# A change to a kernel

A Trainium2 kernel in raw Bass. Each change is traced through the code before it is run; then its result is given, and at the end why.

## The inputs

From the reference program:

~~~python
D_MODEL = 1024
BATCH = 1
SEQ = 512
DEPTH = 2
HEAD_DIM = 64
N_Q_HEADS = 12
N_KV_HEADS_A = 4
N_MEM_HEADS = 4
N_MEM = 256
MIX_WIDTH = (N_Q_HEADS + N_MEM_HEADS) * HEAD_DIM
W_IN_A = (N_Q_HEADS + 2 * N_KV_HEADS_A + N_MEM_HEADS) * HEAD_DIM
W_IN_B = (3 * N_Q_HEADS + N_MEM_HEADS) * HEAD_DIM
WINDOW = 128
BLOCK = 128
GRID_W = 64
NA_ROWS_MAX = 8
NA_COLS = 16
D_FF = -(-8 * D_MODEL // (3 * 256)) * 256
N_LAYERS_A = (DEPTH + 1) // 2
N_LAYERS_B = DEPTH // 2
EPS = 1e-6
NEG_INF = -1e30
N_META = 16
D_CONV = 512
CONV_A_WIDTH = 3
DN_HEADS = 4
DN_HEAD_DIM = 128
DN_DIM = DN_HEADS * DN_HEAD_DIM
DN_CONV_WIDTH = 4
DN_CHUNK = 64
D_MIX = D_CONV + DN_DIM
IN_DIM = 3 * D_CONV + 4 * DN_DIM + 2 * DN_HEADS
SWA_HEADS = 16
SWA_KV_HEADS = 4
SWA_HEAD_DIM = 64
SWA_WINDOW = 128
SWA_BLOCK = 128
D_FF_2 = 2816
FFN_CONV_WIDTH = 3
N_EVEN = (DEPTH + 1) // 2
N_ODD = DEPTH // 2
_drawn_inputs = setup_inputs
def setup_inputs(seed=0):
    out = dict(first_inputs(seed))
    for name, value in second_inputs(seed + 1).items():
        if name != "x":
            out[name + "_2"] = value
    return out
def setup_inputs(seed=0):
    import zlib
    import numpy as np
    out = dict(_drawn_inputs(seed))
    spreads = {}
    factors = {'norm_mix': 3.776,
     'norm_mem': 8.0,
     'sink_a': 78.351,
     'dn_norm_w_2': 3.446,
     'swa_q_norm_w_2': 8.0,
     'swa_k_norm_w_2': 8.0,
     'swa_sinks_2': 8.0}
    for name, (base, spread) in spreads.items():
        noise = np.random.default_rng([zlib.crc32(name.encode()), seed]).standard_normal(out[name].shape)
        drawn = base * np.exp(spread * noise) if base else spread * noise
        out[name] = __import__('jax').numpy.asarray(drawn.astype(out[name].dtype))
    for name, factor in factors.items():
        out[name] = (out[name] * factor).astype(out[name].dtype)
    return out
~~~

## The kernel

This version passes the check below. Parts that the changes do not touch are left out, as marked.

~~~python
import math
from contextlib import ExitStack, contextmanager
import concourse.bass as bass
from concourse import mybir
P = 128
D = 1024
DT = D // P
META = 16
SEQ = 512
TOK = META + SEQ
HALF = TOK // 2
MEM = 256
HD = 64
FF_T = 2816 // P
FF_G = 2
FF_J = FF_T // FF_G
UP, DOWN = DT, FF_J
EPS = 1e-6
NEG = -1e30
RING = 2
# ... lines 21 to 27 left out
DN_H = 4
LEVELS = 7
# ... lines 30 to 38 left out
        self.h, self.to, self.pre, self.post = h, to, pre, post
        self.nf, self.nv = nf, nv
        self.nt, self.blocks, self.bias, self.sink = nt, blocks, bias, sink
        self.qt, self.kt, self.group, self.y = qt, kt, group, y
# ... lines 43 to 47 left out
def plan():
# ... lines 49 to 55 left out
    def add(kind, **kw):
# ... lines 57 to 71 left out
    def tail(gain, blk, layer, conv, following):
        up = norm(gain, blk)
        add("out", blk=blk, y2=conv and layer == 0, post=up, to=1 - side[0])
        slabs(DT, UP)
        side[0] = 1 - side[0]
        add("ffn", blk=blk, layer=layer, conv=conv, pre=up, post=following and norm(*following), to=side[0])
        for _ in range(FF_G):
            slabs(2 * FF_J, UP)
            slabs(DT, DOWN)
        c["ffn"] += 1
# ... lines 82 to 95 left out
        s_blocks.append(dict(q=META + P * b, nq=P, keys=[(KEY_STEP * (b - 1), P + KEY_STEP)],
                             chunks=[(0, P, b - 1), (KEY_STEP, P, b), (P, META, 4)], bias="band"))
# ... lines 98 to 114 left out
    tail(7, 2, 0, True, (8, 2))
    proj(10, 2, 2)
    out[-1].what = "qk"
    out[-1].queries = ()
    c["tn"] += 10
    att(nt=8, blocks=s_blocks, bias="band", sink=1, qt=0, kt=8, group=4, y=0, layer=3)
    tail(9, 2, 1, True, None)
    return out, kinds
CHUNKS = [(0, META)] + [(META + P * b, P) for b in range(4)]
# ... lines 124 to 135 stand in the diff
            for c in range(len(CHUNKS)):
                for i, name in enumerate(names):
                    at[part, engine, c, name] = c * len(names) + i + 1
    seen = dict(pe=0, dve=0, act=0, pool=0)
    for c in range(len(CHUNKS)):
        for s in levels_of(c):
            last = s == levels_of(c)[-1]
            for engine, names in (("pe", ["z", "xz"] if last else ["z", "xx", "xz"]),
                                  ("dve", ["xt"] if last else ["x", "xt"]), ("act", ["z"]), ("pool", ["am"])):
# ... lines 145 to 148 left out
def build(nc, d):
# ... lines 150 to 154 left out
    with ctx:
        def sb(name, shape, dt=f32):
            return ctx.enter_context(nc.sbuf_tensor(name, shape, dt))
        def sem(name):
            return ctx.enter_context(nc.semaphore(name))
# ... lines 160 to 164 left out
        ident, ones, halves, tri = (cst[:, i * P:(i + 1) * P] for i in range(4))
# ... lines 166 to 178 left out
        rows = sb("rows", [P, 12 + 16 + 8])
# ... lines 180 to 188 left out
        def region(name, words):
            at = nc.sbuf_base
# ... lines 191 to 203 left out
        small = region("small", 13664)
        h_at, wide_at = [0, WIDE], [2 * DT * TOK, 0]
        h_hi, h_lo, act_hi, act_lo, qk, val, y_sb = [], [], [], [], [], [], []
# ... lines 207 to 217 left out
        qkv = big("qkv", [P, 12, TOK], f32, wide_at[0])
# ... lines 219 to 228 left out
        k_hi, k_lo = (small(n, [P, 2, 4 * KEY_STEP], f32r) for n in ("k_hi", "k_lo"))
        v_st = small("v_st", [P, 2, 5, P])
        sq = small("sq", [P, 2, TOK], f32, 7400)
        root = small("root", [P, 2, TOK])
        normed_o = small("normed_o", [P, 2, TOK])
        gated = small("gated", [P, TOK], f32, 4096)
        prod = small("prod", [P, TOK])
        padded = small("padded", [P, 2, 3 + TOK])
        rstd_sq = small("rstd_sq", [P, TOK], f32, 10600)
# ... lines 238 to 261 stand in the diff
        def bank(k):
            return ps[:, k * BANK:(k + 1) * BANK]
        def chunks(blk):
            return {0: [(0, 0, MEM)], 1: [(0, META, SEQ)], 2: [(0, 0, HALF), (BANK, HALF, HALF)]}[blk]
        def acc(s, blk):
# ... lines 267 to 274 left out
        def quad(k, n):
            return ps[:, k * BANK:k * BANK + DN_H * n].rearrange("p (h n) -> p h n", h=DN_H)
# ... lines 277 to 280 left out
        mem_loaded, cst_loaded, loaded = sem("mem_loaded"), sem("cst_loaded"), sem("loaded")
        raw_full = [sem(f"raw_full{s}") for s in range(RING)]
        hi_done, lo_done, pe_done = sem("hi_done"), sem("lo_done"), sem("pe_done")
        acc_free = [sem(f"acc_free{s}") for s in range(RING)]
        f_root, f_mean, f_rstd, col_done = (sem(n) for n in ("f_root", "f_mean", "f_rstd", "col_done"))
        sq_ready, sq_added, ssq_done, ln_ready, rstd_ready = (
            sem(n) for n in ("sq_ready", "sq_added", "ssq_done", "ln_ready", "rstd_ready"))
        h_hi_ready, h_ready = sem("h_hi_ready"), sem("h_ready")
        hi_staged, qk_staged, v_staged, s_done, max_ready, p_ready = (
            sem(n) for n in ("hi_staged", "qk_staged", "v_staged", "s_done", "max_ready", "p_ready"))
        pt_done, pv_done, inv_ready, rec_ready = (sem(n) for n in ("pt_done", "pv_done", "inv_ready", "rec_ready"))
        pt_ready = [sem(f"pt_ready{h}") for h in range(2)]
        y_moved, y_ready, y_hi_ready, y_lo_ready = (sem(n) for n in ("y_moved", "y_ready", "y_hi_ready", "y_lo_ready"))
        alibi_full, rpb_full, rpb_masked = sem("alibi_full"), sem("rpb_full"), sem("rpb_masked")
        gate_ready, silu_ready, act_hi_ready, act_ready = (
# ... lines 296 to 307 stand in the diff
        COLS = {0: [(0, P), (P, P)], 1: [(META + P * b, P) for b in range(4)],
                2: [(META + P * b, P) for b in range(4)] + [(0, META)]}
        col_bank = bank(7)[:, 300:340].rearrange("p (c n) -> p c n", n=8)
        dn_at = delta_steps()
        PIECES = 6
# ... lines 313 to 316 left out
                    body(i)
        class Chunk:
            def __init__(self, c):
                self.c, (self.t0, self.n) = c, CHUNKS[c]
                self.tok = slice(self.t0, self.t0 + self.n)
# ... lines 322 to 338 stand in the diff
                nb = len(st.blocks)
                self.b, self.slot, self.tile_slot = pos % nb, pos % 2, pos // nb
                self.c = st.blocks[self.b]
                self.nq, self.n = self.c["nq"], sum(n for _, n in self.c["keys"])
                self.tile = 2 * g + pos // nb
# ... lines 344 to 363 left out
        def _(sp):
# ... lines 365 to 371 left out
            sp.dma_start(rows[:, 0:12], d["sink_a"].partition_broadcast(P)).then_inc(loaded, 16)
            sp.dma_start(rows[:, 12:28], d["sink_b"].partition_broadcast(P)).then_inc(loaded, 16)
            sp.dma_start(rows[:, 28:36], d["dn_rows"].partition_broadcast(P)).then_inc(loaded, 16)
            sp.dma_start(w_ba[:, :, :], d["w_ba"].rearrange("(m p) t -> p m t", p=P)).then_inc(loaded, 16)
            def load_slabs(q, s, size, src, at):
                sp.wait_ge(lo_done, 2 * (2 * q + s - 1))
                sp.dma_start(raw[:, s, 0:size * P], src[at]).then_inc(raw_full[s], 16)
            at, seen = RING, {UP: RING, DOWN: 0}
            def stream(upto):
                nonlocal at
                upto = min(upto, n_slabs)
                while at < upto:
# ... lines 384 to 387 left out
                    src, first, q0 = d["slabs8" if size == UP else "slabs11"], seen[size], at // 2
# ... lines 389 to 392 left out
                    at = end
# ... lines 394 to 413 left out
            for n, st in enumerate(stages):
                if st.kind == "even":
                    stream(st.slab0)
                    sp.wait_ge(y_lo_ready, st.pair0)
                    sp.dma_start(dn_cst[:, :], d["dn_consts"]).then_inc(loaded, 16)
# ... lines 419 to 433 left out
        def _(pool):
            def split_lo(q, s, size):
                for n, (a, b) in enumerate(((0, size // 2), (size // 2, size))):
                    pool.wait_ge(hi_done, 2 * (2 * q + s) + n + 1)
                    nc.gpsimd.tensor_tensor(w_lo[:, s, a * P:b * P], raw[:, s, a * P:b * P],
                                            w_hi[:, s, a * P:b * P].bitcast(f32), ALU.subtract).then_inc(lo_done, 1)
            at = 0
            def stream(upto):
                nonlocal at
                upto = min(upto, n_slabs)
                while at < upto:
# ... lines 445 to 451 left out
                    at = end
            def prepare(st):
# ... lines 454 to 465 left out
                def stage_k(i):
                    if st.bias == "band":
                        at = i // st.group + st.kt
# ... lines 469 to 476 left out
                        nc.gpsimd.tensor_tensor(lo[:, :, 0:P], keys, hi[:, :, 0:P].bitcast(f32),
                                                ALU.subtract).then_inc(qk_staged, 1)
                        return
                    if st.bias is None:
                        src, kt = mk[:, st.layer, i, :], slice(0, MEM)
                    else:
                        src, kt = qk[st.h][:, i // st.group + st.kt, t], t
                    split(k_hi[:, i % 2, kt], k_lo[:, i % 2, kt], src, 2 * (i + st.tile0) + 2).then_inc(qk_staged, 1)
# ... lines 485 to 547 left out
            def gated_split(st):
                pool.wait_ge(ba_done, 1)
                for s in range(RING):
                    pool.wait_ge(acc_free[s], st.slab0 // 2)
                for m in range(4):
                    nc.gpsimd.tensor_copy(h_hi[st.h][:, m, :], conv_y[:, m, :]).then_inc(gated_hi, 1)
                    pool.wait_ge(gated_hi, m + 1)
                    nc.gpsimd.tensor_tensor(h_lo[st.h][:, m, :], conv_y[:, m, :], h_hi[st.h][:, m, :].bitcast(f32),
                                            ALU.subtract).then_inc(gated_lo, 1)
            def head_split(st):
                for j in range(4):
                    pool.wait_ge(head_hi, j + 1)
                    nc.gpsimd.tensor_tensor(h_lo[st.h][:, 4 + j, :], normed_o[:, j % 2, :],
# ... lines 561 to 578 stand in the diff
                if st.kind == "delta":
                    stream(st.slab0)
                    delta(st)
                if st.kind == "tn" and st.what == "head":
                    head_split(st)
                if st.kind == "proj":
                    stream(st.slab0 + st.nf + st.nv)
                if st.kind == "att":
                    nxt = stages[n + 1] if stages[n + 1].kind == "att" else None
                    before = next(t for t in reversed(stages[:n]) if t.kind in ("proj", "att"))
# ... lines 589 to 591 left out
        def _(act):
# ... lines 593 to 633 left out
            def root_mean(nm):
                act.wait_ge(ssq_done, nm.n + 1)
                if nm.dual:
# ... lines 637 to 639 left out
                    nc.scalar.activation(rstd_f[:, SEQ_T], rstd_f[:, SEQ_T], ACT.Exp, scale=-0.5).then_inc(f_root, 1)
# ... lines 641 to 644 left out
                    nc.scalar.activation(rstd[:, :], rstd[:, :], ACT.Exp, scale=-0.5).then_inc(f_rstd, 1)
# ... lines 646 to 650 left out
                nc.scalar.activation(rstd[:, t], rstd[:, t], ACT.Exp, scale=-0.5).then_inc(rstd_ready, 1)
# ... lines 652 to 767 left out
            def even(st):
# ... lines 769 to 787 left out
                act.wait_ge(ba_dve, 4)
                nc.scalar.activation(dn_s[:, 1, :, :], ba[:, :, 0:DN_H], ACT.Exp, scale=-1.0).then_inc(ba_act, 1)
                nc.scalar.activation(dn_s[:, 3, :, :], dn_s[:, 2, :, :], ACT.Exp).then_inc(ba_act, 1)
                nc.scalar.activation(ea[:, :], a_log, ACT.Exp).then_inc(ba_act, 1)
                act.wait_ge(ba_act, 2)
                nc.scalar.activation(dn_s[:, 3, :, :], dn_s[:, 3, :, :], ACT.Ln, bias=1.0).then_inc(ba_act, 1)
                for j in range(8):
                    s = j % 2
                    nc.scalar.activation(sq[:, s, :], qkv[:, j, :], ACT.Square).then_inc(tn_sq, 1)
# ... lines 797 to 803 left out
                    nc.scalar.activation(root[:, s, :], root[:, s, :], ACT.Exp, scale=-0.5).then_inc(tn_r, 1)
# ... lines 805 to 807 left out
            def heads_norm(st):
                _, _, scale = tn_segments(st)
                q0 = st.slab0 // 2
                def pair(i):
                    j = 2 * i + st.tn0
                    for s in range(RING):
                        act.wait_ge(acc_free[s], i + q0 + 1)
                        nc.scalar.activation(sq[:, s, :], qk[st.h][:, 2 * i + s, :], ACT.Square).then_inc(tn_sq, 1)
# ... lines 816 to 821 left out
                    for s in range(RING):
                        act.wait_ge(tn_rt, j + s + 1)
                        nc.scalar.activation(root[:, s, :], root[:, s, :], ACT.Exp, scale=-0.5).then_inc(tn_r, 1)
# ... lines 825 to 827 left out
            def tile_norm(st):
                buf, segs, scale = tn_segments(st)
                done = st.tn0
                for start, n, _ in segs:
                    def body(i):
# ... lines 833 to 835 left out
                        for s in range(RING):
# ... lines 837 to 840 left out
                            nc.scalar.activation(halves_of(root[:, s, :], 2), acc(2 + s, 2), ACT.Ln, scale=scale,
                                                 bias=eps_col).then_inc(tn_rt, 1)
                        for s in range(RING):
                            act.wait_ge(tn_rt, 2 * i + s + done + 1)
                            nc.scalar.activation(root[:, s, :], root[:, s, :], ACT.Exp, scale=-0.5).then_inc(tn_r, 1)
                        for s in range(RING):
# ... lines 847 to 877 stand in the diff
                elif st.kind == "proj":
                    first_pair(st)
                    if st.what == "qk":
                        heads_norm(st)
                    else:
                        split_ahead(st.slab0 // 2 + 1, (st.nf + st.nv) // 2 - 1)
                elif st.kind == "out":
                    split_and_round(st.slab0 // 2, st.post, st.to, UP, UP)
                elif st.kind == "att":
# ... lines 887 to 896 left out
        def _(pe):
# ... lines 898 to 903 left out
            def slab(q, s, blk, hi, lo, nb=UP, made=None, at=0):
                begin(q, s)
                for k in range(nb):
                    if k == nb // 2:
                        second_half(q, s)
                    if made is not None:
                        pe.wait_ge(made, at + k + 1)
# ... lines 911 to 1000 left out
            def attend(st):
# ... lines 1002 to 1016 left out
                def turn(p):
                    for h in range(2):
                        u = 2 * p.count + h
                        pe.wait_ge(p_ready, u + 1)
                        if counted(p.count):
                            pe.wait_ge(pt_ready[h], p.count)
                        for j, (col, n, _) in enumerate(p.c["chunks"]):
                            last = nc.tensor.transpose(bank(4 + h)[0:n, j * P:j * P + p.nq],
                                                       s_sb[0:p.nq, p.slot, h, 1 + col:1 + col + n],
                                                       ident[0:p.nq, 0:p.nq])
                        last.then_inc(pt_done, 1)
                def values(p):
# ... lines 1029 to 1042 left out
                    nc.tensor.transpose(out[:, P:P + p.nq],
                                        p_rec[0:p.nq, p.slot, :],
                                        ident[0:p.nq, 0:p.nq]).then_inc(pv_done, 1)
# ... lines 1046 to 1065 left out
            def ffn(st):
                hi, lo, a_hi, a_lo = h_hi[st.h], h_lo[st.h], act_hi[st.h], act_lo[st.h]
                for g in range(FF_G):
# ... lines 1069 to 1072 left out
                    for s in range(RING):
                        slab(q0 + FF_J, s, st.blk, a_hi, a_lo, nb=DOWN, made=act_ready,
                             at=st.ffn0 * FF_T + g * FF_J)
                    many(q0 + FF_J + 1, DT // 2 - 1, st.blk, a_hi, a_lo, nb=DOWN)
            def even(st):
# ... lines 1078 to 1081 left out
                pe.wait_ge(ba_dve, 2)
# ... lines 1083 to 1089 left out
                last.then_inc(ba_done, 1)
                pe.wait_ge(ba_dve, 4)
# ... lines 1092 to 1099 left out
            def tile_norm(st):
                buf, segs, _ = tn_segments(st)
# ... lines 1102 to 1111 left out
            def delta(st):
                def heads(out, lhs, rhs):
                    for h in range(DN_H):
                        last = nc.tensor.matmul(out[:, h, :], lhs(h), rhs(h), start=True, stop=True)
                    return last
                def turn(out, src, n):
                    for h in range(DN_H):
                        last = nc.tensor.transpose(out[:, h, :], src(h), ident[0:n, 0:n])
                    return last
                def first_product(k, s):
# ... lines 1122 to 1128 stand in the diff
                    else:
                        k.after(pe, "levels", "dve", ("x", s - 1))
                    heads(quad(4, n)[0:n], lambda h: a_lv[0:n, s % 2, h, 0:n], lambda h: k.x_m[0:n, h, 0:n])\
                        .then_inc(d_sem["levels", "pe"], 1)
                def second_products(k, s):
                    n = k.n
                    k.after(pe, "levels", "act", ("z", s))
                    if s != k.levels[0]:
                        k.after(pe, "levels", "dve", ("xt", s - 1))
                    if s != k.levels[-1]:
                        heads(quad(5, n)[0:n], lambda h: k.x_t[0:n, h, 0:n], lambda h: z_m[0:n, h, 0:n])\
                            .then_inc(d_sem["levels", "pe"], 1)
                    heads(quad(6, n)[0:n], lambda h: z_m[0:n, h, 0:n], lambda h: k.x_t[0:n, h, 0:n])\
                        .then_inc(d_sem["levels", "pe"], 1)
# ... lines 1143 to 1162 stand in the diff
                        heads(quad(2, P), lambda h: k_dec[0:n, h, :], lambda h: v_new[0:n, h, :]).then_inc(done, 1)
# ... lines 1164 to 1175 stand in the diff
                            .then_inc(done, 1)
# ... lines 1177 to 1185 stand in the diff
                        tail(old, i)
                    if here:
                        second_products(here, here.levels[i])
                    if new:
                        pre(new, i)
# ... lines 1191 to 1213 left out
        def _(dve):
# ... lines 1215 to 1232 left out
            def tt(*a, **kw):
                settle()
                busy[0] = True
                return nc.vector.tensor_tensor(*a, **kw)
            def ts(*a, **kw):
                settle()
                busy[0] = True
                return nc.vector.tensor_scalar(*a, **kw)
            def copy(*a, **kw):
                settle()
                busy[0] = True
                return nc.vector.tensor_copy(*a, **kw)
# ... lines 1245 to 1256 left out
            def fill(*a, **kw):
                settle()
                busy[0] = True
                return nc.vector.memset(*a, **kw)
# ... lines 1261 to 1269 left out
            def rest_of_tile(nm, src, hi, lo, k):
# ... lines 1271 to 1278 left out
                stt(lo[:, k, SEQ_T], src[:, k, SEQ_T], gain_both[:, k:k + 1], hi[:, k, SEQ_T].bitcast(f32),
                    ALU.mult, ALU.subtract).then_inc(h_ready, 1)
            def add_square(nm, k):
# ... lines 1282 to 1284 left out
                tt(sums, sums, acc(2 + n % 2, blk), ALU.add).then_inc(sq_added, 1)
                if nm.dual:
                    wait(sq_ready, n + 2)
                    tt(sq_sum_f[:, META_T], sq_sum_f[:, META_T], bank(7)[:, 0:META], ALU.add)
                    tt(sq_sum_f[:, SEQ_T], sq_sum_f[:, SEQ_T], acc(3, 1), ALU.add).then_inc(sq_added, 1)
# ... lines 1290 to 1372 left out
            def attend(st):
# ... lines 1374 to 1378 left out
                def scores(p):
# ... lines 1380 to 1395 left out
                    for h in range(2):
                        first = 3e38
                        if st.sink is not None:
                            first = neg_sinks[st.sink][0:p.nq, bass.ds(2 * p.tile + h, 1)]
# ... lines 1400 to 1440 left out
            def residual(q0, blk, nm, to):
                def add(m, i, s):
                    ended(i + q0, s)
                    xm = halves_of(x[:, m, span(blk)], blk)
# ... lines 1445 to 1455 left out
            def ffn(st):
# ... lines 1457 to 1461 left out
                for g in range(FF_G):
                    q0 = (st.slab0 + g * (2 * FF_J + DT)) // 2
                    def body(j):
                        done = j + st.ffn0 * FF_T + g * FF_J
                        ended(j + q0, 0)
                        if st.conv:
# ... lines 1468 to 1473 left out
                            stt(turned, shifted(0), w[0], turned, ALU.mult, ALU.add).then_inc(gate_ready, 1)
# ... lines 1475 to 1482 left out
                        tt(halves_of(act_lo[st.h][:, j, t], st.blk), prod_ps,
                           halves_of(act_hi[st.h][:, j, t].bitcast(f32), st.blk), ALU.subtract).then_inc(act_ready, 1)
# ... lines 1485 to 1487 left out
            def taps(out, src, w, sem_, first):
                n = len(w)
                for j in range(n):
# ... lines 1491 to 1494 left out
                    else:
                        wait(sem_, first + j)
# ... lines 1497 to 1500 left out
            def even(st):
                q0 = st.slab0 // 2
                for s in range(RING):
                    fill(padded[:, s, 0:3], 0.0).then_inc(padded_zero, 1)
                copy(w_ba_hi[:, :, :], w_ba[:, :, :]).then_inc(ba_dve, 1)
                wait(ba_dve, 1)
                tt(w_ba_lo[:, :, :], w_ba[:, :, :], w_ba_hi[:, :, :].bitcast(f32), ALU.subtract)\
                    .then_inc(ba_dve, 1)
# ... lines 1509 to 1532 left out
                fill(ba[:, :, :], 0.0).then_inc(ba_dve, 1)
                wait(ba_done, 1)
# ... lines 1535 to 1538 left out
                stt(dn_s[:, 2, :, :], dn_s[:, 0, :, :], -1.0, dn_s[:, 0, :, :], ALU.mult, ALU.min).then_inc(ba_dve, 1)
# ... lines 1540 to 1551 left out
                        .then_inc(acc_free[1], 1)
                    taps(acc(2, 2), padded[:, 0, :], [a_taps[:, j, k:k + 1] for k in range(3)], ev_in, 36 + 2 * j)
                    scaled(halves_of(conv_y[:, j, :], 2), acc(2, 2), st.pre)
                    l2_tile(2 * j + 1)
                wait(ba_act, 4)
# ... lines 1557 to 1563 stand in the diff
                    v = halves_of(conv_y[:, j, :], 2)
                    tt(v, v, acc(j % 2, 2), ALU.mult).then_inc(acc_free[j % 2], 1)
            def tile_norm(st):
                buf, segs, _ = tn_segments(st)
                done = st.tn0
# ... lines 1569 to 1590 left out
            def delta():
                def per_token(v, m):
                    return v.unsqueeze(2).to_broadcast([v.shape[0], DN_H, m])
                def all_heads(m, n):
                    return m[0:n, 0:n].unsqueeze(1).to_broadcast([n, DN_H, n])
# ... lines 1596 to 1603 stand in the diff
                        after(k, "levels", "pe", ("xx", s))
                        tt(k.x_m[k.sq4], k.x_m[k.sq4], quad(5, n)[0:n], ALU.subtract).then_inc(done, 1)
                    after(k, "levels", "pe", ("xz", s))
                    tt(k.x_t[k.sq4], k.x_t[k.sq4], quad(6, n)[0:n], ALU.subtract).then_inc(done, 1)
# ... lines 1608 to 1663 stand in the diff
                        tail(old, i)
                    if new:
                        pre(new, i)
            for n, st in enumerate(stages):
                if st.kind == "memkv":
                    memkv(st)
                elif st.kind == "proj":
# ... lines 1671 to 1677 left out
                elif st.kind == "even":
                    even(st)
                elif st.kind == "tn":
                    tile_norm(st)
                elif st.kind == "delta":
                    delta()
def constants():
# ... lines 1685 to 1691 stand in the diff
    parts.append((p >> 1 == c >> 1) & (p % 2 == 0) & (c % 2 == 1))
    dn_consts = np.concatenate([np.asarray(a, np.float32) for a in parts], axis=1)
    parts = [p == c, np.ones((P, P)), p // HD == c // HD, p <= c]
    col = np.arange(GRID)
    start = np.clip(col - 8, 0, GRID - 16)
    inside = (col[None, :] >= start[:, None]) & (col[None, :] < start[:, None] + 16)
    parts.append(zero(np.tile(inside, (2, 1))))
    prev, cur = zero(c > p), zero(c <= p)
# ... lines 1700 to 1707 left out
def kernel(x, mem, norm_mix, norm_ffn, norm_mem, norm_final, w_in_a, sink_a, w_in_b, rpb_b, w_mem_kv, w_out,
# ... lines 1709 to 1721 left out
    def ffn_slabs(up, down):
        gate, val = slabs_of(up[:, :FF_T * P]), slabs_of(up[:, FF_T * P:])
        both = np.stack([gate, val], 1).reshape(FF_G, 2 * FF_J, P, DT * P)
# ... lines 1725 to 1731 left out
    def tail(w_o, up, down):
        eight.append(slabs_of(w_o))
        both, dn = ffn_slabs(up, down)
        for g in range(FF_G):
            eight.append(both[g])
            eleven.append(dn[g])
# ... lines 1738 to 1749 left out
    consts, dn_consts, alibi = constants()
# ... lines 1751 to 1777 left out
~~~

## The check

Each version is built for the chip and then run in the instruction-level simulator with its race detector on. The run must end, and the outputs must be finite and agree with the reference within bounds. A version can fail by a data race, a semaphore race, a deadlock, NaN or inf, wrong values, a read of memory that it has not written, or a refusal by the build. The simulator fills memory that was never written with NaN and refuses most reads of bytes that still belong to an earlier tile.

## Change 1, to the kernel above

~~~diff
--- before.py
+++ after.py
@@ -124,12 +124,9 @@
 def levels_of(c):
     return [s for s in range(1, LEVELS) if (1 << s) < CHUNKS[c][1]]
 def delta_steps():
-    pre = dict(pe=["rows", "dcol", "kk", "kq", "at"],
-               dve=["gb", "row", "dcol", "dlast", "dt", "dtm", "dl", "dlm", "a1", "a", "qk", "at",
-                    "x1", "x", "xt1", "xt"],
-               act=["erow", "edec", "elast", "edt", "edl"])
-    tail = dict(pe=["vt", "ks", "kt", "vn", "o", "s"],
-                dve=["bed", "r1", "r2", "r", "kd", "qd", "s1", "s", "o"], act=["vn"])
+    pre = dict(pe=["rows", "dcol", "kk", "kq", "at", "xm"], dve=["dcol", "d", "dlast", "a1", "a", "qk"],
+               act=["gb", "erow", "elast", "abs", "e", "at", "xm"], pool=["em", "first", "xt"])
+    tail = dict(pe=["vks", "kt", "vn", "o", "s"], dve=["res", "kd", "s1", "s"], act=["vn", "o"], pool=["ke", "qe"])
     at = {}
     for part, engines in (("pre", pre), ("tail", tail)):
         for engine, names in engines.items():
@@ -238,24 +235,23 @@
         rstd_f = small("rstd_f", [P, TOK])
         sq_sum_f = small("sq_sum_f", [P, TOK])
         four = [P, DN_H, P]
-        gb, row, dt_, dl_, a_m, z_m, k_dec, q_dec, state = (
+        gb, diff, e_m, em_t, a_m, z_m, k_dec, q_era, k_era, state = (
             small(n, four, f32, 0 if n == "gb" else None)
-            for n in ("gb", "row", "dt_", "dl_", "a_m", "z_m", "k_dec", "q_dec", "state"))
+            for n in ("gb", "diff", "e_m", "em_t", "a_m", "z_m", "k_dec", "q_era", "k_era", "state"))
         a_ts, x_ms, x_ts = ([small(f"{n}{e}", four) for e in range(2)] for n in ("a_t", "x_m", "x_t"))
         qk_ts, erows = ([small(f"{n}{e}", four) for e in range(3)] for n in ("qk_t", "erow"))
         a_lv = small("a_lv", [P, 2, DN_H, P])
-        dn_cst = small("dn_cst", [P, d["dn_consts"].shape[1]], f32, 12200)
+        neg_ident = small("neg_ident", [P, P])
+        dn_cst = small("dn_cst", [P, d["dn_consts"].shape[1]], f32, 12416)
         res, v_new = big("res", four, f32, wide_at[0] + 20 * TOK), big("v_new", four)
-        r1 = q_dec
-        after_eq, before = (dn_cst[:, i * P:(i + 1) * P] for i in range(2))
-        level_mask = [dn_cst[:, (2 + i) * P:(3 + i) * P] for i in range(LEVELS + 1)]
+        level_mask = [dn_cst[:, i * P:(i + 1) * P] for i in range(LEVELS + 1)]
         first_level, first_level_t = level_mask[LEVELS - 1], level_mask[LEVELS]
         ba = sb("ba", [P, 5, 8])
         rpb_raw = sb("rpb_raw", [P, 2, RPB_R - 1, GRID])
         dn_s = sb("dn_s", [P, 4, 5, DN_H])
         gate, beta = sb("gate", [P, 5, DN_H]), sb("beta", [P, 5, DN_H])
-        dcol, dlast, bed, ea = (sb(n, [P, DN_H]) for n in ("dcol", "dlast", "bed", "ea"))
-        edecs, elasts = sb("edec", [P, 3, DN_H]), sb("elast", [P, 3, DN_H])
+        dcol, dlast, ea = (sb(n, [P, DN_H]) for n in ("dcol", "dlast", "ea"))
+        elasts = sb("elast", [P, 3, DN_H])
         w_ba = sb("w_ba", [P, DT, 8])
         w_ba_hi, w_ba_lo = sb("w_ba_hi", [P, DT, 8], f32r), sb("w_ba_lo", [P, DT, 8], f32r)
         ps = ctx.enter_context(nc.psum_tensor("ps", [P, 8 * BANK], f32))
@@ -296,12 +292,12 @@
             sem(n) for n in ("gate_ready", "silu_ready", "act_hi_ready", "act_ready"))
         padded_zero = sem("padded_zero")
         ev_in, ev_tap, ev_conv, ev_silu = (sem(n) for n in ("ev_in", "ev_tap", "ev_conv", "ev_silu"))
-        ba_done, ba_dve, ba_act = sem("ba_done"), sem("ba_dve"), sem("ba_act")
+        ba_done, ba_dve, ba_act, gate_made = sem("ba_done"), sem("ba_dve"), sem("ba_act"), sem("gate_made")
         tn_sq, tn_ms, tn_rt, tn_r, tn_out = (sem(n) for n in ("tn_sq", "tn_ms", "tn_rt", "tn_r", "tn_out"))
         head_step, head_ready, head_hi, head_lo, gated_hi, gated_lo = (
             sem(n) for n in ("head_step", "head_ready", "head_hi", "head_lo", "gated_hi", "gated_lo"))
         d_sem = {(part, engine): sem(f"{part}_{engine}") for part in ("pre", "levels", "tail")
-                 for engine in ("pe", "dve", "act", "pool")[:4 if part == "levels" else 3]}
+                 for engine in ("pe", "dve", "act", "pool")}
         stored = sem("stored")
         N_FIRST, N_LOADS = 2, 6
         META_T, SEQ_T = slice(0, META), slice(META, TOK)
@@ -322,17 +318,18 @@
                 self.levels = levels_of(c)
                 self.a_t, self.x_m, self.x_t = a_ts[c % 2], x_ms[c % 2], x_ts[c % 2]
                 self.qk_t, self.erow = qk_ts[c % 3], erows[c % 3]
-                self.edec, self.elast = edecs[:, c % 3, :], elasts[:, c % 3, :]
+                self.elast = elasts[:, c % 3, :]
                 self.sq4 = (slice(0, self.n), slice(None), slice(0, self.n))
             def after(self, engine, part, maker, name):
                 engine.wait_ge(d_sem[part, maker], dn_at[part, maker, self.c, name])
         def rounds():
             for r in range(-1, len(CHUNKS) + 1):
                 for i in range(PIECES):
-                    here = Chunk(r) if 0 <= r < len(CHUNKS) and i < len(levels_of(r)) else None
+                    mid = Chunk(r) if 0 <= r < len(CHUNKS) else None
+                    here = mid if mid and i < len(mid.levels) else None
                     old = Chunk(r - 1) if r >= 1 else None
                     new = Chunk(r + 1) if r + 1 < len(CHUNKS) else None
-                    yield here, old, new, i
+                    yield here, mid, old, new, i
         class Pair:
             def __init__(self, st, g, pos):
                 self.st, self.g, self.pos = st, g, pos
@@ -561,18 +558,38 @@
                                             h_hi[st.h][:, 4 + j, :].bitcast(f32), ALU.subtract).then_inc(head_lo, 1)
             def delta(st):
                 pool.wait_ge(loaded, 16 * N_LOADS + 16)
-                for k in (Chunk(c) for c in range(len(CHUNKS))):
-                    n = k.n
-                    k.after(pool, "pre", "dve", "at")
-                    for s in k.levels:
-                        if s - 2 in k.levels:
-                            k.after(pool, "levels", "pe", ("z", s - 2))
-                        elif k.c:
-                            Chunk(k.c - 1).after(pool, "levels", "pe", ("z", levels_of(k.c - 1)[-1]))
-                        nc.gpsimd.tensor_tensor(a_lv[0:n, s % 2, :, 0:n], k.a_t[k.sq4],
-                                                level_mask[s - 1][0:n, 0:n].unsqueeze(1).to_broadcast([n, DN_H, n]),
-                                                ALU.mult).then_inc(d_sem["levels", "pool"], 1)
-                    if k.c == 0:
+                def over_heads(out, a, b, op, part):
+                    nc.gpsimd.tensor_tensor(out, a, b, op).then_inc(d_sem[part, "pool"], 1)
+                def all_heads(m, n):
+                    return m[0:n, 0:n].unsqueeze(1).to_broadcast([n, DN_H, n])
+                for here, mid, old, new, i in rounds():
+                    if here:
+                        s, n = here.levels[i], here.n
+                        if i == 0:
+                            here.after(pool, "pre", "act", "at")
+                            if here.c:
+                                past = Chunk(here.c - 1)
+                                past.after(pool, "levels", "pe", ("z", past.levels[-1]))
+                        elif i >= 2:
+                            here.after(pool, "levels", "pe", ("z", s - 2))
+                        over_heads(a_lv[0:n, s % 2, :, 0:n], here.a_t[here.sq4], all_heads(level_mask[s - 1], n),
+                                   ALU.mult, "levels")
+                    if new and i == 2:
+                        new.after(pool, "pre", "act", "e")
+                        over_heads(em_t[new.sq4], e_m[new.sq4], all_heads(tri, new.n), ALU.mult, "pre")
+                    if mid and i == 4:
+                        k = mid
+                        if old:
+                            old.after(pool, "tail", "pe", "o")
+                        over_heads(k_era[:, :, 0:k.n], qkv[:, 4:8, k.tok], k.erow[:, :, 0:k.n], ALU.mult, "tail")
+                        over_heads(q_era[:, :, 0:k.n], qkv[:, 0:4, k.tok], k.erow[:, :, 0:k.n], ALU.mult, "tail")
+                    if new and i == 5:
+                        n = new.n
+                        new.after(pool, "pre", "act", "at")
+                        over_heads(new.x_t[new.sq4], new.a_t[new.sq4], all_heads(first_level_t, n), ALU.mult, "pre")
+                        new.after(pool, "pre", "pool", "first")
+                        over_heads(new.x_t[new.sq4], all_heads(ident, n), new.x_t[new.sq4], ALU.subtract, "pre")
+                    if not old and new and new.c == 1 and i == 5:
                         gated_split(st)
                         stream(st.slab0 + 2)
             for n, st in enumerate(stages):
@@ -847,31 +864,52 @@
                             act.wait_ge(head_ready, 2 * i + s + 1)
                             nc.scalar.activation(h_hi[st.h][:, 4 + 2 * i + s, :], normed_o[:, s, :], ACT.Copy)\
                                 .then_inc(head_hi, 1)
-                    act.wait_ge(d_sem["tail", "dve"], dn_at["tail", "dve", len(CHUNKS) - 1, "o"])
+                    act.wait_ge(d_sem["tail", "act"], dn_at["tail", "act", len(CHUNKS) - 1, "o"])
                     peeled(act.Fori, n // 2, body)
                     done += n
             def delta():
-                for here, old, new, i in rounds():
+                def spread_gate(k):
+                    nc.scalar.activation(gb[0:k.n, :, :], gate[:, k.c, :][0:k.n].unsqueeze(2).to_broadcast([k.n, DN_H, P]),
+                                         ACT.Copy).then_inc(d_sem["pre", "act"], 1)
+                def level(k, s):
+                    k.after(act, "levels", "pe", ("z", s))
+                    nc.scalar.activation(z_m[k.sq4], quad(4, k.n)[0:k.n], ACT.Copy).then_inc(d_sem["levels", "act"], 1)
+                def tail(k, i):
+                    done = d_sem["tail", "act"]
+                    if i == 2:
+                        k.after(act, "tail", "pe", "vn")
+                        nc.scalar.activation(v_new[0:k.n, :, :], quad(7, P)[0:k.n], ACT.Copy, scale=-1.0).then_inc(done, 1)
+                    if i == 4:
+                        k.after(act, "tail", "pe", "o")
+                        nc.scalar.activation(qkv[:, 8:12, k.tok], quad(3, k.n), ACT.Copy).then_inc(done, 1)
+                def pre(k, i):
+                    n, done = k.n, d_sem["pre", "act"]
+                    if i == 0:
+                        k.after(act, "pre", "pe", "rows")
+                        nc.scalar.activation(k.erow[:, :, 0:n], quad(0, n), ACT.Exp).then_inc(done, 1)
+                        k.after(act, "pre", "dve", "dlast")
+                        nc.scalar.activation(k.elast[0:n, :], dlast[0:n, :], ACT.Exp).then_inc(done, 1)
+                    if i == 1:
+                        nc.scalar.activation(e_m[k.sq4], diff[k.sq4], ACT.Abs).then_inc(done, 1)
+                        k.after(act, "pre", "act", "abs")
+                        nc.scalar.activation(e_m[k.sq4], e_m[k.sq4], ACT.Exp, scale=-1.0).then_inc(done, 1)
+                    if i == 4:
+                        k.after(act, "pre", "pe", "at")
+                        nc.scalar.activation(k.a_t[k.sq4], quad(0, n)[0:n], ACT.Copy).then_inc(done, 1)
+                    if i == 5:
+                        k.after(act, "pre", "pe", "xm")
+                        nc.scalar.activation(k.x_m[k.sq4], quad(1, n)[0:n], ACT.Copy).then_inc(done, 1)
+                        if k.c + 1 < len(CHUNKS):
+                            spread_gate(Chunk(k.c + 1))
+                act.wait_ge(gate_made, 1)
+                spread_gate(Chunk(0))
+                for here, _, old, new, i in rounds():
                     if here:
-                        s = here.levels[i]
-                        here.after(act, "levels", "pe", ("z", s))
-                        nc.scalar.activation(z_m[here.sq4], quad(4, here.n)[0:here.n], ACT.Copy)\
-                            .then_inc(d_sem["levels", "act"], 1)
-                    if old and i == 2:
-                        old.after(act, "tail", "pe", "vn")
-                        nc.scalar.activation(v_new[0:old.n, :, :], quad(7, P)[0:old.n], ACT.Copy)\
-                            .then_inc(d_sem["tail", "act"], 1)
-                    if new and i == 2:
-                        n, done = new.n, d_sem["pre", "act"]
-                        new.after(act, "pre", "dve", "dlast")
-                        nc.scalar.activation(new.erow[:, :, 0:n], row[:, :, 0:n], ACT.Exp).then_inc(done, 1)
-                        nc.scalar.activation(new.edec[0:n, :], dcol[0:n, :], ACT.Exp).then_inc(done, 1)
-                        nc.scalar.activation(new.elast[0:n, :], dlast[0:n, :], ACT.Exp).then_inc(done, 1)
-                        new.after(act, "pre", "dve", "dtm")
-                        nc.scalar.activation(dt_[new.sq4], dt_[new.sq4], ACT.Exp).then_inc(done, 1)
-                    if new and i == 3:
-                        new.after(act, "pre", "dve", "dlm")
-                        nc.scalar.activation(dl_[new.sq4], dl_[new.sq4], ACT.Exp).then_inc(d_sem["pre", "act"], 1)
+                        level(here, here.levels[i])
+                    if old:
+                        tail(old, i)
+                    if new:
+                        pre(new, i)
             for st in stages:
                 if st.kind == "memkv":
                     memkv(st)
@@ -1122,7 +1160,7 @@
                     n, first = k.n, s == k.levels[0]
                     k.after(pe, "levels", "pool", ("am", s))
                     if first:
-                        k.after(pe, "pre", "dve", "xt")
+                        k.after(pe, "pre", "act", "xm")
                         if k.c:
                             past = Chunk(k.c - 1)
                             past.after(pe, "levels", "dve", ("xt", past.levels[-1]))
@@ -1143,20 +1181,27 @@
                 def tail(k, i):
                     n, done = k.n, d_sem["tail", "pe"]
                     if i == 0:
-                        turn(quad(7, P)[0:n], lambda h: qkv[:, 8 + h, k.tok], P).then_inc(done, 1)
+                        k.after(pe, "tail", "pool", "qe")
+                        pe.wait_ge(gate_made, 3)
                         if k.c:
-                            Chunk(k.c - 1).after(pe, "tail", "dve", "o")
-                        heads(quad(3, P)[0:n], lambda h: qkv[:, 4 + h, k.tok], lambda h: state[:, h, :]).then_inc(done, 1)
+                            Chunk(k.c - 1).after(pe, "tail", "dve", "s")
+                            Chunk(k.c - 1).after(pe, "tail", "act", "o")
+                        for h in range(DN_H):
+                            nc.tensor.matmul(quad(3, P)[0:n, h, :], k_era[:, h, 0:n], state[:, h, :],
+                                             start=True, stop=False)
+                            last = nc.tensor.matmul(quad(3, P)[0:n, h, :], qkv[:, 8 + h, k.tok], neg_ident[:, :],
+                                                    start=False, stop=True)
+                        last.then_inc(done, 1)
                         turn(quad(2, P)[0:n], lambda h: qkv[:, 4 + h, k.tok], P).then_inc(done, 1)
                     if i == 2:
-                        k.after(pe, "tail", "dve", "r")
+                        k.after(pe, "tail", "dve", "res")
                         k.after(pe, "levels", "dve", ("xt", k.levels[-1]))
                         heads(quad(7, P)[0:n], lambda h: k.x_t[0:n, h, 0:n], lambda h: res[0:n, h, :]).then_inc(done, 1)
                     if i == 3:
-                        k.after(pe, "tail", "dve", "qd")
+                        k.after(pe, "tail", "dve", "kd")
                         k.after(pe, "tail", "act", "vn")
                         for h in range(DN_H):
-                            nc.tensor.matmul(quad(3, n)[:, h, :], state[:, h, :], q_dec[:, h, 0:n], start=True, stop=False)
+                            nc.tensor.matmul(quad(3, n)[:, h, :], state[:, h, :], q_era[:, h, 0:n], start=True, stop=False)
                             last = nc.tensor.matmul(quad(3, n)[:, h, :], v_new[0:n, h, :], k.qk_t[0:n, h, 0:n],
                                                     start=False, stop=True)
                         last.then_inc(done, 1)
@@ -1164,12 +1209,13 @@
                 def pre(k, i):
                     n, done = k.n, d_sem["pre", "pe"]
                     if i == 0:
-                        k.after(pe, "pre", "dve", "gb")
+                        k.after(pe, "pre", "act", "gb")
                         heads(quad(0, n), lambda h: gb[0:n, h, :], lambda h: tri[0:n, 0:n]).then_inc(done, 1)
                         nc.tensor.matmul(bank(1)[0:n, 0:DN_H], tri[0:n, 0:n], gate[0:n, k.c, :], start=True, stop=True)\
                             .then_inc(done, 1)
                     if i == 2:
-                        k.after(pe, "pre", "dve", "dcol")
+                        k.after(pe, "pre", "dve", "dlast")
+                        k.after(pe, "pre", "act", "erow")
                         heads(quad(0, n)[0:n], lambda h: qkv[:, 4 + h, k.tok], lambda h: qkv[:, 4 + h, k.tok])\
                             .then_inc(done, 1)
                         heads(quad(1, n)[0:n], lambda h: qkv[:, 4 + h, k.tok], lambda h: qkv[:, h, k.tok])\
@@ -1177,9 +1223,13 @@
                     if i == 4:
                         k.after(pe, "pre", "dve", "a")
                         turn(quad(0, n)[0:n], lambda h: a_m[0:n, h, 0:n], n).then_inc(done, 1)
+                    if i == 5:
+                        k.after(pe, "pre", "dve", "qk")
+                        k.after(pe, "pre", "pool", "xt")
+                        turn(quad(1, n)[0:n], lambda h: k.x_t[0:n, h, 0:n], n).then_inc(done, 1)
                 for s in range(RING):
                     pe.wait_ge(acc_free[s], st.slab0 // 2)
-                for here, old, new, i in rounds():
+                for here, _, old, new, i in rounds():
                     if here:
                         first_product(here, here.levels[i])
                     if old:
@@ -1557,7 +1607,7 @@
                 stt(dn_s[:, 3, :, :], dn_s[:, 0, :, :], 0.0, dn_s[:, 3, :, :], ALU.max, ALU.add)
                 ts(dn_s[:, 1, :, :], dn_s[:, 1, :, :], 1.0, None, ALU.add)
                 stt(gate[:, :, :], dn_s[:, 3, :, :], -1.0, ea[:, :].unsqueeze(1).to_broadcast([P, 5, DN_H]),
-                    ALU.mult, ALU.mult)
+                    ALU.mult, ALU.mult).then_inc(gate_made, 1)
                 recip(beta[:, :, :], dn_s[:, 1, :, :])
                 for j in range(4):
                     ended(q0 + 12 + j // 2, j % 2)
@@ -1596,8 +1646,6 @@
                 def after(k, part, maker, name):
                     settle()
                     k.after(dve, part, maker, name)
-                def spread_gate(k):
-                    copy(gb[0:k.n, :, :], per_token(gate[:, k.c, :][0:k.n], P)).then_inc(d_sem["pre", "dve"], 1)
                 def level(k, s):
                     n, done = k.n, d_sem["levels", "dve"]
                     if s != k.levels[-1]:
@@ -1608,56 +1656,37 @@
                 def tail(k, i):
                     n, done = k.n, d_sem["tail", "dve"]
                     if i == 0:
-                        tt(bed[0:n, :], beta[:, k.c, :][0:n], k.edec[0:n, :], ALU.mult).then_inc(done, 1)
+                        after(k, "tail", "pe", "vks")
+                        tt(res[0:n, :, :], quad(3, P)[0:n], per_token(beta[:, k.c, :][0:n], P), ALU.mult)\
+                            .then_inc(done, 1)
+                    if i == 1:
                         after(k, "tail", "pe", "kt")
-                        tt(r1[0:n, :, :], quad(3, P)[0:n], per_token(bed[0:n, :], P), ALU.mult).then_inc(done, 1)
-                        tt(res[0:n, :, :], quad(7, P)[0:n], per_token(beta[:, k.c, :][0:n], P), ALU.mult)\
-                            .then_inc(done, 1)
-                        tt(res[0:n, :, :], res[0:n, :, :], r1[0:n, :, :], ALU.subtract).then_inc(done, 1)
-                    if i == 1:
                         tt(k_dec[0:n, :, :], quad(2, P)[0:n], per_token(k.elast[0:n, :], P), ALU.mult).then_inc(done, 1)
-                        tt(q_dec[:, :, 0:n], qkv[:, 0:4, k.tok], k.erow[:, :, 0:n], ALU.mult).then_inc(done, 1)
                     if i == 4:
                         after(k, "tail", "pe", "o")
                         tt(state[:, :, :], state[:, :, :], per_token(k.erow[:, :, n - 1], P), ALU.mult).then_inc(done, 1)
                         after(k, "tail", "pe", "s")
                         tt(state[:, :, :], state[:, :, :], quad(2, P), ALU.add).then_inc(done, 1)
-                        copy(qkv[:, 8:12, k.tok], quad(3, n)).then_inc(done, 1)
                 def pre(k, i):
                     n, done = k.n, d_sem["pre", "dve"]
                     if i == 0:
-                        after(k, "pre", "pe", "rows")
-                        copy(row[:, :, 0:n], quad(0, n)).then_inc(done, 1)
                         after(k, "pre", "pe", "dcol")
                         copy(dcol[0:n, :], bank(1)[0:n, 0:DN_H]).then_inc(done, 1)
-                    if i == 1:
-                        tt(dlast[0:n, :], row[0:n, :, n - 1], dcol[0:n, :], ALU.subtract).then_inc(done, 1)
-                        tt(dt_[k.sq4], row[k.sq4], per_token(dcol[0:n, :], n), ALU.subtract).then_inc(done, 1)
-                        tt(dt_[k.sq4], dt_[k.sq4], all_heads(after_eq, n), ALU.add).then_inc(done, 1)
-                    if i == 2:
-                        tt(dl_[k.sq4], per_token(dcol[0:n, :], n), row[k.sq4], ALU.subtract).then_inc(done, 1)
-                        tt(dl_[k.sq4], dl_[k.sq4], all_heads(before, n), ALU.add).then_inc(done, 1)
+                        tt(diff[k.sq4], quad(0, n)[0:n], per_token(dcol[0:n, :], n), ALU.subtract).then_inc(done, 1)
+                        tt(dlast[0:n, :], quad(0, n)[0:n, :, n - 1], dcol[0:n, :], ALU.subtract).then_inc(done, 1)
                     if i == 3:
                         after(k, "pre", "pe", "kk")
-                        after(k, "pre", "act", "edl")
-                        tt(a_m[k.sq4], quad(0, n)[0:n], dl_[k.sq4], ALU.mult).then_inc(done, 1)
+                        after(k, "pre", "act", "e")
+                        tt(a_m[k.sq4], quad(0, n)[0:n], e_m[k.sq4], ALU.mult).then_inc(done, 1)
                         tt(a_m[k.sq4], a_m[k.sq4], per_token(beta[:, k.c, :][0:n], n), ALU.mult).then_inc(done, 1)
                     if i == 4:
                         after(k, "pre", "pe", "kq")
-                        tt(k.qk_t[k.sq4], quad(1, n)[0:n], dt_[k.sq4], ALU.mult).then_inc(done, 1)
-                        after(k, "pre", "pe", "at")
-                        copy(k.a_t[k.sq4], quad(0, n)[0:n]).then_inc(done, 1)
-                    if i == 5:
-                        tt(k.x_m[k.sq4], a_m[k.sq4], all_heads(first_level, n), ALU.mult).then_inc(done, 1)
-                        tt(k.x_m[k.sq4], all_heads(ident, n), k.x_m[k.sq4], ALU.subtract).then_inc(done, 1)
-                        tt(k.x_t[k.sq4], k.a_t[k.sq4], all_heads(first_level_t, n), ALU.mult).then_inc(done, 1)
-                        tt(k.x_t[k.sq4], all_heads(ident, n), k.x_t[k.sq4], ALU.subtract).then_inc(done, 1)
-                        if k.c + 1 < len(CHUNKS):
-                            spread_gate(Chunk(k.c + 1))
+                        after(k, "pre", "pool", "em")
+                        tt(k.qk_t[k.sq4], quad(1, n)[0:n], em_t[k.sq4], ALU.mult).then_inc(done, 1)
                 wait(loaded, 16 * N_LOADS + 16)
-                fill(state[:, :, :], 0.0)
-                spread_gate(Chunk(0))
-                for here, old, new, i in rounds():
+                fill(state[:, :, :], 0.0).then_inc(gate_made, 1)
+                ts(neg_ident[:, :], ident, -1.0, None, ALU.mult).then_inc(gate_made, 1)
+                for here, _, old, new, i in rounds():
                     if here:
                         level(here, here.levels[i])
                     if old:
@@ -1685,7 +1714,7 @@
     import numpy as np
     p, c = np.arange(P)[:, None], np.arange(P)[None, :]
     zero = lambda ok: np.where(ok, 0.0, NEG)
-    parts = [zero(c >= p), zero(p > c)]
+    parts = []
     for s in range(1, LEVELS):
         parts.append((p >> (s + 1) == c >> (s + 1)) & ((p >> s) & 1 == 0) & ((c >> s) & 1 == 1))
     parts.append((p >> 1 == c >> 1) & (p % 2 == 1) & (c % 2 == 0))
~~~

### Trace

1. The diff in order.
- `delta_steps`: new name lists; PE pre 6, DVE pre 6, ACT pre 7, Pool pre 3; tail PE 5, DVE 4, ACT 2, Pool 2.
- Buffers: `diff`, `e_m`, `em_t`, `q_era`, `k_era`, `neg_ident` in `small`; `dn_cst` moves to 12416 and loses two masks; `edecs` and `bed` go.
- Semaphores: `gate_made`, plus Pool ones for pre and tail. `rounds` yields `mid`.
- Pool: `am`, `em`, `ke`/`qe`, `first`/`xt`; `gated_split` moves to round 0, i=5.
- ACT: `gb`, exponentials, copies from banks 0, 1, 3, 7.
- PE: `vks` accumulates in bank 3; `xm` is a transpose into bank 1; waits are renamed.
- DVE: fewer steps; `diff` and `dlast` read bank 0. `constants` drops two parts.

2. Do emission orders match the lists? ACT for chunk 0 emits gb before round -1, then erow, elast, abs, e, at, xm (2 to 7), and gb of chunk 1 as 8. The list gives 1*7+1 = 8. DVE emits dcol, d, dlast, a1, a, qk. Pool emits em, first, xt. Tail PE is vks, kt, vn, o, s; Pool's ke and qe of chunk c come in round c, in chunk order. Last chunk: tail act "o" is 4*2+2 = 10, and ten increments occur. The counts agree.

3. Does the new layout fit? A `four` tile is 512 words. Ten end at 5120; a_t, x_m and x_t pairs end at 8192; three qk_t end at 9728, three erow at 11264, `a_lv` at 12288, `neg_ident` at 12416. `dn_cst` holds 6+2 masks, 1024 words, ending at 13440 of 13664. `level_mask[6]` and `[7]` are still the two first-level masks. No overlap inside this set.

4. Is the arithmetic preserved? Gates are negative, so for c >= p the old exp(row - dcol) equals exp(-|diff|), and `tri` is p <= c. `a_m` is now unmasked, but `a_t` is read only through level masks with c's bit set and p's clear, and through `first_level_t`; these select the transposed strict lower part. x_m is the transpose of I - a_t*mask, as before. `vks` gives erow*k·S - v, `res` is beta times that, and `scale=-1.0` on v_new restores the sign. The state update is unchanged. Values match.

5. Is anything read before its write? PE waits `gate_made` 3: gate, state fill, `neg_ident`, all DVE increments in order. ACT waits 1 before `spread_gate`, which is the gate itself. Pool's k_era reads erow(c) after `here.after(pool, "pre", "act", "at")` at i=0 of the same round, and at follows erow on ACT; this holds for chunk 0 as well (levels 1, 2, 3). Each new tile has its producer ahead.

6. Can shared tiles be overwritten early?
- `k_era`/`q_era`: Pool waits tail PE "o" of the old chunk, after both reads.
- `gb`: chunk c+1's write follows ACT's wait on rows(c).
- `e_m`: abs(c) follows elast's wait on dlast(c); DVE's qk(c-1), which waited Pool em(c-1), lies before it. `em_t` is covered by the same chain.
- erow slot c%3: rows(c) issues on PE after vks(c-1), which waits tail DVE "s" of c-2, later than s of c-3. Its last reader is finished.
- `x_t`: Pool waits at(c), which PE issues after vn(c-2). The Trainium skill states that matmuls complete in program order.
- Pool's in-place x_t has `new.after(pool, "pre", "pool", "first")`.

7. Do PE writes meet readers of one bank? Bank 0: kk waits dlast and erow; at waits a; next rows waits gb, behind ACT's at and xm. Bank 1: kq follows DVE's dcol copy; xm waits qk; next dcol follows gb. Bank 2: kt follows the wait on s; s follows kd. Bank 3: vks waits ACT "o"; o follows `res` through vn. Bank 7: o(c) waits ACT vn(c), so vn(c+1) is clear. No write is loose.

8. Do two readers share a bank? ACT's erow reads `quad(0, n)` after rows. DVE's `diff` and `dlast` read the same quad after dcol. No wait stands between them. The Trainium skill's PSUM page says ACT and DVE reads of one bank and quadrant collide on silicon, reads against reads included. No bytes change, so a simulator's race between a write and another access does not arise from values; whether its detector counts read pairs is not shown. This stays open.

9. Does a cycle form? Round 0: Pool i=2 waits ACT e (i=1), which needs DVE dlast (i=0) and PE z of level 2, whose am was issued at Pool i=1. Pool i=4 waits PE o, which needs only kd (i=1) and vn (i=2). PE's xm at i=5 waits qk (i=4) and Pool xt (i=5), which waits ACT at (i=4) and so PE at (i=4). Round -1 starts from the initial gb; in round 5 `mid` and `new` are None. `gated_split` fires once, when r is 0. All edges point backward.

10. What of the exit into the head norm? ACT now waits its own tail "o" for chunk 4 before squaring qkv rows 8 to 11; that is the right producer. `sq` at 7400 to 8456 overlays x_t and qk_t, last read by PE vn and o, which are complete by then. DVE's last state add touches `state` and bank 2, not `sq` or `root`. `normed_o` overlays erow, but DVE itself writes it after its read of erow, with the drain of `settle()` between. The renamed wait suffices.

11. Are operands legal? Pool touches only SBUF; each DVE op has at most one PSUM input; ACT writes fp32 to SBUF; starts are partition 0. `ACT.Abs` is a filler function in every set per the skill's ScalarE page. Nothing here is refusable on the printed lines.

12. Weighing: every write is ordered and the algebra agrees. The one exposed spot is the unordered ACT/DVE pair of reads in bank 0, possible as a bank conflict only if read pairs are counted. The riskiest new write is Pool's over `k_era`, closed by `old.after(pool, "tail", "pe", "o")`. The forecast is a pass, with a bank conflict as the main alternative.

Verdict before the run: it passes the check (chance of passing: 72 in 100).

### Result

The version failed with a data race.

~~~text
PsumBankConflict: PSUM bank conflict (core 0): DVE READ(ps) and the earlier Activation READ(ps) both use PSUM bank 0, partitions 0-31, and nothing orders them: the earlier instruction is Activation instruction #1064 and engine DVE is only synchronized with Activation instructions through #1063.
Prior Instruction I-4386 : ACT Activation wait:S[pre_pe]>=1 out=[dt.float32@erow0_109_set:[[512, 128], [128, 4], [1, 16]]] in=[dt.float32@ps_set:[[4096, 128], [1, 64]], 0, 1, 0] func=ActivationFunctionType.Exp  update:S[pre_act]++1
Current Instruction I-17770 : DVE TensorTensor out=[dt.float32@diff_91_set:[[512, 16], [128, 4], [1, 16]]] in=[dt.float32@ps_set:[[4096, 16], [1, 64]], dt.float32@dcol_set:[[4, 16], [1, 4], [0, 16]]] op=AluOpType.subtract  update:S[pre_dve]++1
~~~

## Trying a fix

Step 8 found this. Activation #1064 is the `erow0` `ACT.Exp` reading PSUM bank 0, waiting `S[pre_pe]>=1`; I-17770 is DVE's `diff` subtract on the same bank, partitions 0-31. DVE is synchronized only through #1063, so it needs a wait on "erow", which also covers `dlast`.

~~~diff
--- before.py
+++ after.py
@@ -1673,4 +1673,5 @@
                         after(k, "pre", "pe", "dcol")
                         copy(dcol[0:n, :], bank(1)[0:n, 0:DN_H]).then_inc(done, 1)
+                        after(k, "pre", "act", "erow")
                         tt(diff[k.sq4], quad(0, n)[0:n], per_token(dcol[0:n, :], n), ALU.subtract).then_inc(done, 1)
                         tt(dlast[0:n, :], quad(0, n)[0:n, :, n - 1], dcol[0:n, :], ALU.subtract).then_inc(done, 1)
~~~

The wait puts both DVE reads of bank 0 behind ACT's `erow` read in every chunk. It adds no increment, so no count moves, and no cycle: `erow` waits only for PE "rows" and earlier ACT work, while ACT's wait on "dlast" stands after `erow`. On the printed lines the other banks shared by ACT and DVE, 1 and 3, are handed over through PE waits. The remaining risk is an overlay fault in left-out lines that this stop hid. Chance of passing: 86 in 100.

The patched version passed the check.

The run confirms that the wait on "erow" ends the bank 0 conflict and that no second fault was hidden in this check; the patched version was not run on a chip. It is a real order between the two readers, so it cures the fault. It gives up the overlap of `diff` with ACT's `erow` read, while the `dcol` copy stays ahead of the wait.

## Why change 1 failed

The rule is in the Trainium skill's PSUM page: two engines may not use one bank in the same quadrant at once, and reads against reads count. Before the change only DVE read this result in bank 0, with `copy(row[:, :, 0:n], quad(0, n))`, and ACT exponentiated `row` in SBUF. On a chip, reads that overlap raise `PSUM_COLLISION`, by the same page, and mostly give the readers wrong data; that overlap on this kernel is not run.

The trace in hindsight. Step 8 found the pair and the rule, then left it open, on the ground that "No bytes change" and that the detector might not count read pairs. The check section does not name bank conflicts, but step 8 itself had cited the rule that two reads collide. With "No wait stands between them" already written, it should have closed as the failure. Step 12 then weighed it as a mere alternative.

Step 7 framed its question as PE writes against readers, so its chain for bank 0 said nothing about ACT against DVE.

Step 6 has a wrong index. In the round where chunk c is `new`, `old` is `Chunk(r - 1)`, which is chunk c-2, so rows(c) follows vks(c-2), which waits DVE "s" of c-3; the step said vks(c-1) and s of c-2. The conclusion survives, since "s" of c-3 comes after the last read of that erow slot.

To carry over. When a change makes a second engine read a PSUM result directly instead of an SBUF copy, look for a wait between the two readers of that bank and quadrant; a shared wait on the producing matmul does not order them, and two reads collide as surely as a read and a write.
